# A change to a kernel

A Trainium2 kernel in raw Bass. Each change is traced through the code before it is run; then its result is given, and at the end why.

## The inputs

From the reference program:

~~~python
D_MODEL = 1024
BATCH = 1
SEQ = 512
DEPTH = 1
N_HEADS = 8
HEAD_DIM = 64
ATTN_WIDTH = N_HEADS * HEAD_DIM
IDX_HEADS = 4
IDX_DIM = 64
TOPK_MAX = 256
Q_BLOCK = 128
POOL_WINDOWS = (2, 4, 8, 16)
POOL_GROUPS = 4
POOL_GROUP_DIM = 128
POOL_WIDTH = POOL_GROUPS * POOL_GROUP_DIM
D_FF = 2816
CONV_WIDTH = 3
EPS = 1e-6
N_MOD = 6
IN_SIZES = (ATTN_WIDTH, ATTN_WIDTH, ATTN_WIDTH,
            IDX_HEADS * IDX_DIM, IDX_DIM, IDX_HEADS,
            POOL_WIDTH,
            D_MODEL, D_MODEL)
IN_TOTAL = sum(IN_SIZES)
kernel_name = "hybrid_dsa_pool_convffn_block"
_drawn_inputs = setup_inputs
def setup_inputs(seed: int = 0) -> dict:
    key = jax.random.key(seed)
    ks = jax.random.split(key, 20)
    f = jnp.float32
    D = D_MODEL
    nrm = lambda k, shape, fan: jax.random.normal(k, shape, f) * (fan ** -0.5)
    return {
        "x": jax.random.normal(ks[0], (BATCH, SEQ, D), f),
        "c": jax.random.normal(ks[1], (BATCH, D), f),
        "w_ada": nrm(ks[2], (DEPTH, D, N_MOD * D), D) * 0.5,
        "b_ada": jax.random.normal(ks[3], (DEPTH, N_MOD * D), f) * 0.02,
        "norm1_g": 1.0 + 0.05 * jax.random.normal(ks[4], (DEPTH, D), f),
        "w_in": nrm(ks[5], (DEPTH, D, IN_TOTAL), D),
        "q_norm_g": 1.0 + 0.05 * jax.random.normal(ks[6], (DEPTH, HEAD_DIM), f),
        "k_norm_g": 1.0 + 0.05 * jax.random.normal(ks[7], (DEPTH, HEAD_DIM), f),
        "w_attn_br": nrm(ks[8], (DEPTH, ATTN_WIDTH, D), ATTN_WIDTH),
        "w_pool_grp": nrm(ks[9], (DEPTH, POOL_GROUPS, POOL_GROUP_DIM, POOL_GROUP_DIM), POOL_GROUP_DIM),
        "pool_scale": 1.0 + 0.1 * jax.random.normal(ks[10], (DEPTH, POOL_WIDTH), f),
        "w_pool_br": nrm(ks[11], (DEPTH, POOL_WIDTH, D), POOL_WIDTH),
        "w_out": nrm(ks[12], (DEPTH, D, D), D),
        "norm2_g": 1.0 + 0.05 * jax.random.normal(ks[13], (DEPTH, D), f),
        "w_up": nrm(ks[14], (DEPTH, D, 2 * D_FF), D),
        "conv_w": nrm(ks[15], (DEPTH, CONV_WIDTH, 2 * D_FF), CONV_WIDTH),
        "conv_b": jax.random.normal(ks[16], (DEPTH, 2 * D_FF), f) * 0.02,
        "w_down": nrm(ks[17], (DEPTH, D_FF, D), D_FF),
    }
def setup_inputs(seed=0):
    import zlib
    import numpy as np
    out = dict(_drawn_inputs(seed))
    spreads = {}
    factors = {'norm1_g': 3.005,
     'q_norm_g': 8.0,
     'k_norm_g': 8.0,
     'pool_scale': 3.569,
     'norm2_g': 3.736,
     'conv_b': 8.0}
    for name, (base, spread) in spreads.items():
        noise = np.random.default_rng([zlib.crc32(name.encode()), seed]).standard_normal(out[name].shape)
        drawn = base * np.exp(spread * noise) if base else spread * noise
        out[name] = __import__('jax').numpy.asarray(drawn.astype(out[name].dtype))
    for name, factor in factors.items():
        out[name] = (out[name] * factor).astype(out[name].dtype)
    return out
~~~

## The kernel

This version passes the check below. Parts that the changes do not touch are left out, as marked.

~~~python
from contextlib import ExitStack
import concourse.bass as bass
from concourse import mybir
F32 = mybir.dt.float32
F32R = mybir.dt.float32r
ALU = mybir.AluOpType
ACT = mybir.ActivationFunctionType
AX_X = mybir.AxisListType.X
P = 128
S, D, FF = 512, 1024, 2816
H, HD = 8, 64
IH = 4
# ... lines 13 to 15 left out
NT = S // P
KD = D // P
KA = H * HD // P
KF = FF // P
NPAIR = H // 2
WINDOWS = (2, 4, 8, 16)
PAD = 16
WU = KD * P
C_Q, C_K, C_V, C_QI, C_KI = 0, 512, 1024, 1536, 1792
C_U = C_KI + HD + IH
C_GA, C_GP = C_U + 512, C_U + 512 + D
# ... lines 27 to 31 left out
NSTAGE = 3
NRING = 3
NBANK = 3
# ... lines 35 to 38 left out
NPAIRS = offset(NT)
STEPS = NT * H
SLOTS = STEPS + 4
# ... lines 42 to 48 stand in the diff
def step_of(t):
    return t // NT ^ 1, ORDER[t % NT]
def filler(t):
    if t >= STEPS:
        return ("ga", (t - STEPS) // 2), "low" if t % 2 else "high"
    kind, p = FILLERS[t // 4]
    return (kind, 2 * p + t // 2 % 2), "low" if t % 2 else "high"
class Schedule:
    def __init__(self):
        self.items = []
        self.units = []
        self.unit = {}
        self.chunk = {}
        self.bank = []
        self.before = []
# ... lines 64 to 67 left out
    def mod(self, j, q):
        self.items.append(("mod", j, q))
        self.mods += 2
        self.last_use.append(("mod", self.mods))
    def load(self, w, columns, k0, k1, names):
        self.items.append(("w", w, columns, k0, k1))
# ... lines 74 to 79 left out
    def opens(self, *named):
        for name, drain in named:
            n = len(self.chunk)
            banks = NBANK - 1 if name[0] in ("gp", "pb") or name in (("mg", NT - 1), ("ga", 0), ("ga", 1)) else NBANK
# ... lines 84 to 93 left out
    def pair(self, w, kind, m, c0, nk, drain):
        self.load(w, (c0 + m * P,), 0, nk, [(kind, m), (kind, m + 1)])
        self.opens(((kind, m), drain), ((kind, m + 1), drain))
def schedule():
# ... lines 98 to 101 left out
    for kind, c0, drain in (("q", C_Q, "dve"), ("k", C_K, "act")):
        for m in range(0, KA, 2):
            s.pair("in", kind, m, c0, KD, drain)
    staged = {}
    for kind, m in (("u", 0), ("u", 1), ("u", 2), ("u", 3), ("v", 0), ("v", 1), ("mg", 0), ("v", 2), ("mg", 1),
                    ("v", 3), ("mg", 2)):
        if kind == "mg":
            s.group(m)
            continue
        if m % 2 == 0:
            s.items.append(("w", "in", ((C_U if kind == "u" else C_V) + m * P,), 0, KD))
            s.last_use.append(None)
            staged[kind] = len(s.items) - 1
        s.units.append((KD, m % 2))
        s.item_of.append(staged[kind])
        s.unit[kind, m] = len(s.units) - 1
        s.opens(((kind, m), "act"))
        if m % 2:
            s.last_use[staged[kind]] = ("unit", len(s.units))
    for n, (kind, p) in enumerate(FILLERS):
        if kind == "gp":
            s.items.append(("w", "in", (C_GP + 2 * p * P,), 0, KD))
            for half in range(2):
                s.units.append((KD, half))
                s.item_of.append(len(s.items) - 1)
                s.unit["gp", 2 * p + half] = len(s.units) - 1
                s.opens((("gp", 2 * p + half), "act"))
                if n == 0 and half == 0:
                    s.group(NT - 1)
# ... lines 131 to 144 stand in the diff
    for m in range(0, KD, 2):
        for k0 in range(0, KF, KD):
            k1 = min(k0 + KD, KF)
# ... lines 148 to 151 left out
def build_layer(nc, x, c, w_ada, b_ada, norm1_g, w_in, q_norm_g, k_norm_g, w_attn_br, w_pool_grp, pool_scale,
                w_pool_br, w_out, norm2_g, w_up, conv_w, conv_b, w_down, out):
    sch = schedule()
# ... lines 155 to 159 left out
    ada = w_ada[0].rearrange("(k p) n -> p k n", p=P)
    weights = {
        "in": w_in[0].rearrange("(k p) n -> p k n", p=P),
        "ab": w_attn_br[0].rearrange("(k p) n -> p k n", p=P),
        "pb": w_pool_br[0].rearrange("(k p) n -> p k n", p=P),
# ... lines 165 to 169 left out
    with ExitStack() as ctx:
# ... lines 171 to 181 left out
        stage = place("stage", [P, NSTAGE, 2 * WU], F32)
        ident = place("ident", [P, P], F32)
        ones = place("ones", [P, P], F32)
# ... lines 185 to 187 left out
        csil = place("csil", [P, KD], F32)
        qgain = place("qgain", [P, 1], F32)
        mod = place("mod", [P, 6 * KD], F32)
# ... lines 191 to 193 left out
        tstat = place("tstat", [P, 4, NT], F32)
# ... lines 195 to 206 left out
        def arena(name, shape, dt, kb):
            return place(name, shape, dt, base + int(kb * K1))
# ... lines 209 to 211 left out
        mrow = arena("mrow", [1, D], F32, 32)
        junk = arena("junk", [P, 2, D], F32, 24)
        ada_first = [[place(f"ada{q}_{j}", [P, 2, D], F32,
# ... lines 215 to 243 left out
        macc = arena("macc", [P, D], F32, 103)
        nrm = arena("nrm", [P, 2, S], F32, 97)
        diag = arena("diag", [P, NT, P], F32, 101)
        merged = arena("merged", [P, 2, KD, S], F32R, 16)
        tga = arena("tga", [P, 2, S], F32, 88)
        msum = arena("msum", [P, 2, S], F32, 84)
        sq2 = arena("sq2", [P, 2, S], F32, 80)
        guT = arena("guT", [P, 2, KF, S], F32R, 0)
        ya = arena("ya", [P, 2, S], F32, 88)
        yb = arena("yb", [P, 2, S], F32, 92)
        ost = arena("ost", [P, 2, NT, P], F32, 96)
        banks = [ctx.enter_context(nc.psum_tensor(f"bank{n}", [P, S], F32)) for n in range(8)]
        SC, PT, OB = banks[3:5], banks[5:7], banks[7]
        HEADS = (OB, banks[2])
        def sem(name):
            return ctx.enter_context(nc.semaphore(name))
        rows_in = sem("rows_in")
        x_in = sem("x_in")
        wgrp_in = sem("wgrp_in")
        ada_in = [[sem(f"ada_in{q}_{j}") for j in range(2)] for q in range(KD // 2)]
        stage_in = [sem(f"stage_in{n}") for n in range(NSTAGE)]
        stored = [sem(f"stored{n}") for n in range(2)]
        consts = sem("consts")
        vecs = sem("vecs")
        high = sem("high")
        low = sem("low")
        used = sem("used")
# ... lines 271 to 280 left out
        mean_ok = sem("mean_ok")
        root_ok = sem("root_ok")
# ... lines 283 to 288 stand in the diff
        mod_col = sem("mod_col")
        mod_ok = sem("mod_ok")
# ... lines 291 to 331 left out
        pair_lo = sem("pair_lo")
# ... lines 333 to 336 left out
        x2_sum = sem("x2_sum")
# ... lines 338 to 347 left out
            def did(self, ins, signal=None):
                signal = self.step if signal is None else signal
                self.n[id(signal)] = self.n.get(id(signal), 0) + 1
                ins.then_inc(signal, 1)
                self.last = (signal, self.n[id(signal)])
                return self.last
# ... lines 354 to 358 left out
        def await_chunk(eng, name):
            eng.wait_ge(used, sch.unit[name] + 1)
# ... lines 361 to 370 left out
        for n, item in enumerate(sch.items):
            slot_total[n % NSTAGE] += 16 * (len(item[2]) if item[0] == "w" else 1)
            landed.append(slot_total[n % NSTAGE])
        def await_item(eng, n):
            eng.wait_ge(stage_in[n % NSTAGE], landed[n])
        def unit_source(n):
            nk, part = sch.units[n]
            item = sch.item_of[n]
# ... lines 379 to 390 left out
        def _(sp):
            def load_item(n):
                item = sch.items[n]
                if n >= NSTAGE:
                    kind, count = sch.last_use[n - NSTAGE]
                    sp.wait_ge({"mod": mod_sum, "unit": low}[kind], count)
                slot = stage[:, n % NSTAGE, :]
                if item[0] == "mod":
                    _, j, q = item
                    sp.dma_start(slot.rearrange("p (k n) -> p k n", k=2), ada[:, 2 * q:2 * q + 2, j * D:(j + 1) * D]
                                 ).then_inc(stage_in[n % NSTAGE], 16)
                    return
                _, w, columns, k0, k1 = item
                if len(columns) == 2:
                    for part, c0 in enumerate(columns):
                        sp.dma_start(slot[:, part * WU:(part + 1) * WU].rearrange("p (k n) -> p k n", n=P),
                                     weights[w][:, k0:k1, c0:c0 + P]).then_inc(stage_in[n % NSTAGE], 16)
# ... lines 408 to 410 left out
                sp.dma_start(slot[:, 0:(k1 - k0) * wide].rearrange("p (k n) -> p k n", n=wide),
                             weights[w][:, k0:k1, c0:c0 + wide]).then_inc(stage_in[n % NSTAGE], 16)
            def load_first(q, j):
                sp.dma_start(ada_first[q][j][:, :, :], ada[:, 2 * q:2 * q + 2, j * D:(j + 1) * D]
                             ).then_inc(ada_in[q][j], 16)
            sp.dma_start(crow[:, :], c[0].rearrange("(k p) -> k p", p=P)).then_inc(c_in, 16)
            for t in range(NT):
                sp.dma_start(xn[:, t, :], x[0, t * P:(t + 1) * P, :]).then_inc(x_in, 16)
            load_first(0, 0)
            for r, src in ((V_ADA, b_ada), (V_NORM1, norm1_g), (V_NORM2, norm2_g), (V_POOL, pool_scale)):
                v = src[0].rearrange("(k p) -> k p", p=P)
                sp.dma_start(rows[r:r + v.shape[0], 0, :], v).then_inc(rows_in, 16)
            load_first(0, 1)
            for r, src in ((V_Q, q_norm_g), (V_K, k_norm_g)):
                for half in range(2):
                    sp.dma_start(rows[r:r + 1, 0, half * HD:(half + 1) * HD], src).then_inc(rows_in, 16)
            load_first(1, 0)
            taps = conv_w[0].rearrange("j (m p) -> (j m) p", p=P)
            sp.dma_start(rows[:, 1, :], taps[0:P, :]).then_inc(rows_in, 16)
            sp.dma_start(rows[0:TAPS * 2 * KF - P, 2, :], taps[P:TAPS * 2 * KF, :]).then_inc(rows_in, 16)
            sp.dma_start(rows[TAPS * 2 * KF - P:(TAPS + 1) * 2 * KF - P, 2, :],
                         conv_b[0].rearrange("(m p) -> m p", p=P)).then_inc(rows_in, 16)
            sp.dma_start(wgrp[:, :, :], w_pool_grp[0].rearrange("g c d -> c g d")).then_inc(wgrp_in, 16)
            for q in range(1, KD // 2):
                for j in range(2):
                    if (q, j) != (1, 0):
                        load_first(q, j)
            for n in range(len(sch.items)):
                load_item(n)
            for m in range(KD):
                sp.wait_ge(out_ok, m + 1)
                sp.dma_start(out_v[:, :, m * P:(m + 1) * P], ost[:, m % 2, :, :]).then_inc(stored[m % 2], 16)
            for n in range(2):
                sp.wait_ge(stored[n], 16 * (KD // 2))
        @block.gpsimd
        def _(pool):
# ... lines 447 to 449 left out
            pool.memset(ones[:, :], 1.0).then_inc(consts, 1)
# ... lines 451 to 466 left out
            def low_parts(upto):
                while summed[0] < upto:
                    n = summed[0]
                    pool.wait_ge(high, n + 1)
                    if n >= NRING:
                        pool.wait_ge(used, n - NRING + 1)
# ... lines 473 to 476 left out
            def window_sums(g):
# ... lines 478 to 483 left out
                src, have = u[g % 2], 1
                while have < WINDOWS[g]:
                    if have > 1:
                        pool.wait_ge(w_step, adds[0])
                    dst = wsum[0] if src is not wsum[0] else wsum[1]
                    last = 2 * have == WINDOWS[g]
                    ins = pool.tensor_tensor(dst[:, 2 * have - 1:], src[:, 2 * have - 1:],
                                             src[:, have - 1:PAD + S - have], ALU.add)
# ... lines 492 to 496 left out
                    src, have = dst, 2 * have
# ... lines 498 to 501 left out
            def k_low(m):
                pool.wait_ge(k_hi, m + 1)
                pool.tensor_tensor(kT[:, 1, m, :], knorm[:, m % 2, :], kT[:, 0, m, :].bitcast(F32),
# ... lines 505 to 510 stand in the diff
            pooled_low(0)
            window_sums(1)
            k_low(0)
            through(("v", 0))
# ... lines 515 to 517 left out
            through(("v", 1))
            k_low(2)
            k_low(3)
            window_sums(3)
            through(("v", 3))
# ... lines 523 to 528 stand in the diff
            me = Progress(act, act_step)
            made = [0]
            def high_parts(upto):
                while made[0] < min(upto, len(sch.units)):
# ... lines 533 to 535 left out
                    else:
                        await_item(act, sch.item_of[n])
                    if n >= NRING:
                        act.wait_ge(used, n - NRING + 1)
                        act.wait_ge(low, n - NRING + 1)
                    me.did(act.activation(unit_split(n, 0), unit_source(n), ACT.Copy), high)
                    made[0] += 1
            def chunk(name):
                await_chunk(act, name)
                high_parts(sch.unit[name] + 1 + NRING)
            def store_copy(m):
# ... lines 547 to 549 left out
                me.did(act.activation(ost[:, m % 2, :, :], PT[m % 2][:, :].rearrange("p (t f) -> p t f", t=NT),
                                      ACT.Copy), out_ok)
            act.wait_ge(c_t, 1)
            me.did(act.activation(csil[:, :], banks[2][:, 0:KD], ACT.Silu), c_silu)
# ... lines 554 to 565 left out
            for half in range(2):
                act.wait_ge(mod_first, 1)
                me.did(act.activation(mrow[:, half * S:(half + 1) * S], banks[half][0:1, :], ACT.Copy), mod_row)
            high_parts(NRING)
            def h_high(which, shift):
                act.wait_ge(mod_ok, shift + (2 if shift == 0 else 1))
# ... lines 572 to 591 left out
            for n in range(2 * KA):
                kind, m = ("q", n) if n < KA else ("k", n - KA)
# ... lines 594 to 602 left out
                else:
                    me.did(act.activation(kraw[:, m, :], bank(name)[:, :], ACT.Copy), drained["act"])
# ... lines 605 to 612 left out
            def v_raw(m):
# ... lines 614 to 616 left out
                me.did(act.activation(vraw[:, m % 2, :], bank(("v", m))[:, :], ACT.Copy), drained["act"])
# ... lines 618 to 622 left out
            def k_spread(m):
                src = stat[:, 2, :].rearrange("p (t h) -> p t h", h=2 * H)[:, :, H + 2 * m:H + 2 * m + 2]
# ... lines 625 to 633 left out
            def u_raw(g):
# ... lines 635 to 637 left out
                me.did(act.activation(u[g % 2][:, PAD:PAD + S], bank(("u", g))[:, :], ACT.Copy), drained["act"])
            def pooled_high(g):
                act.wait_ge(p_ok, g + 1)
                if g >= 2:
                    act.wait_ge(used, sch.unit["mg", g - 2] + 1)
# ... lines 643 to 682 left out
            for t in range(SLOTS):
# ... lines 684 to 699 left out
                if 2 <= t < STEPS + 2:
# ... lines 701 to 706 left out
                    me.did(act.activation(pT[:, t % 2, 0, 0:n], PT[t % 2][:, 0:n], ACT.Copy), pt_hi)
# ... lines 708 to 718 left out
            def merged_high(m):
                act.wait_ge(m_ok, m + 1)
                me.did(act.activation(merged[:, 0, m, :], msum[:, m % 2, :], ACT.Copy, scale=0.5), m_hi)
            for m in range(0, KD, 2):
# ... lines 723 to 725 left out
                for n in (m, m + 1):
                    chunk(("ab", n))
                    merged_high(n)
            for m in range(KD):
                chunk(("wo", m))
                await_drained(act, ("wo", m))
                if m >= 2:
                    act.wait_ge(x2_sum, m - 1)
                me.did(act.activation(sq2[:, m % 2, :], xT[:, m, :], ACT.Square), x2_sq)
            act.wait_ge(mean_ok, 2)
            me.did(act.activation(tstat[:, 2, :], tstat[:, 1, :], ACT.Sqrt), root_ok)
            h_high(1, 3)
            def last_tap(kind, m, y):
                col = m if kind == "ua" else KF + m
                chunk((kind, m))
                me.did(act.activation(y[:, m % 2, :], bank((kind, m))[:, :], ACT.Identity,
                                      bias=conv[:, TAPS * 2 * KF + col:TAPS * 2 * KF + col + 1],
                                      scale=conv[:, (TAPS - 1) * 2 * KF + col:(TAPS - 1) * 2 * KF + col + 1]), y_tap)
            def gu_high(m):
                act.wait_ge(g_ok, m + 1)
                me.did(act.activation(guT[:, 0, m, :], ya[:, m % 2, :], ACT.Copy), gu_hi)
# ... lines 747 to 756 left out
            for m in range(0, KD, 2):
                for n in range(sch.unit["dn", m] - 4, sch.unit["dn", m] + 2):
                    act.wait_ge(used, n + 1)
                    high_parts(n + 1 + NRING)
                    if m and n == sch.unit["dn", m] - 2:
# ... lines 762 to 766 left out
        def _(dve):
# ... lines 768 to 770 left out
            def vectors():
                dve.wait_ge(rows_t, 1)
                me.did(copy_of(vec[:, :], OB[:, 0:V_END]))
                me.did(copy_of(conv[:, 0:P], OB[:, P:2 * P]))
                me.did(copy_of(conv[:, P:(TAPS + 1) * 2 * KF], OB[:, 2 * P:(TAPS + 1) * 2 * KF + P]))
                me.settle()
                me.did(dve.tensor_scalar(qgain[:, :], vec[:, V_Q:V_Q + 1], HD ** -0.5, None, ALU.mult), vecs)
                dve.wait_ge(consts, 11)
                me.did(dve.reciprocal(invn[:, :], invn[:, :]))
            def mod_row_of(j, k):
                q, r = divmod(k, 2)
                if j == 1:
                    if r == 0:
                        dve.wait_ge(ada_in[q][j], 16)
                    row = ada_first[q][j][:, r, :]
                else:
                    item = sch.items.index(("mod", j, q))
                    if r == 0:
                        await_item(dve, item)
                    row = stage[:, item % NSTAGE, r * D:(r + 1) * D]
# ... lines 791 to 798 stand in the diff
                    me.did(dve.scalar_tensor_tensor(out=macc[:, :], in0=row, scalar=csil[:, k:k + 1],
                                                    in1=macc[:, :], op0=ALU.mult, op1=ALU.add), mod_sum)
            def mod_rows(j, q):
                mod_row_of(j, 2 * q)
                mod_row_of(j, 2 * q + 1)
            def mod_vector(j):
                if j == 0:
                    dve.wait_ge(mod_turn, 1)
# ... lines 807 to 813 stand in the diff
                    me.settle()
                    gain = vec[:, V_NORM1:V_NORM1 + KD] if j == 1 else vec[:, V_NORM2:V_NORM2 + KD]
                    me.did(dve.scalar_tensor_tensor(out=gs[:, j // 4, :], in0=mod[:, j * KD:(j + 1) * KD], scalar=1.0,
                                                    in1=gain, op0=ALU.add, op1=ALU.mult))
            def roots(which):
                me.did(dve.tensor_scalar(tstat[:, 1, :], tstat[:, 0, :], 1.0 / D, EPS, ALU.mult, ALU.add), mean_ok)
                dve.wait_ge(root_ok, which + 1)
                me.did(dve.reciprocal(tstat[:, 3, :], tstat[:, 2, :]))
                me.settle()
                for t in range(NT):
                    last = me.did(dve.tensor_scalar(diag[:, t, :], ident[:, :], tstat[:, 3, t:t + 1], None, ALU.mult),
                                  diag_ok)
            def norm(which, shift):
                dve.wait_ge(root_b, which + 1)
                me.settle()
                def low_part(k):
                    dve.wait_ge(h_hi, which * KD + k + 1)
                    me.did(dve.scalar_tensor_tensor(
                        out=hT[:, 1, k, :], in0=nrm[:, k % 2, :], scalar=mod[:, shift * KD + k:shift * KD + k + 1],
                        in1=hT[:, 0, k, :].bitcast(F32), op0=ALU.add, op1=ALU.subtract), h_lo)
                for k in range(KD):
                    if k >= 2:
                        dve.wait_ge(h_lo, which * KD + k - 1)
                    me.did(dve.scalar_tensor_tensor(out=nrm[:, k % 2, :], in0=xT[:, k, :], scalar=gs[:, which, k:k + 1],
                                                    in1=SC[0][:, :], op0=ALU.mult, op1=ALU.mult), n_ok)
# ... lines 839 to 885 left out
            def top_rounds(n):
                for _ in range(n):
                    src = work if rounds[0] else iscore
# ... lines 889 to 912 left out
            def mixed(g):
                dve.wait_ge(part_hi, 4 + KA + g + 1)
                me.did(dve.scalar_tensor_tensor(out=mix[:, 1, g, :], in0=bank(("mg", g))[:, :],
                                                scalar=vec[:, V_POOL + g:V_POOL + g + 1], in1=mix[:, 0, g, :].bitcast(F32),
                                                op0=ALU.mult, op1=ALU.subtract), drained["dve"])
            def pool_mean(g):
                window = WINDOWS[g]
                src, own, mean = wsum[g % 2], u[g % 2], pmean[g % 2]
# ... lines 921 to 962 left out
            for i in range(1, NT):
                me.did(dve.tensor_scalar(dsel[:, offset(i):offset(i + 1)], row_of(work, i), TAKEN_BELOW, BIG,
                                         ALU.is_gt, ALU.mult))
            me.settle()
            for i in range(1, NT):
                me.did(dve.tensor_tensor(dsel[:, offset(i):offset(i + 1)], dsel[:, offset(i):offset(i + 1)],
                                         dist[:, (NT - 1 - i) * P:S], ALU.add), sel_ok)
            v_low(2)
# ... lines 971 to 978 stand in the diff
                    dve.wait_ge(linear, t + 1)
                    dve.wait_ge(score, t + 1)
                    me.did(dve.tensor_tensor_reduce(logit[:, t % 2, 0:n], logit[:, t % 2, 0:n], SC[t % 2][:, 0:n],
                                                    1.0, TAKEN, ALU.add, ALU.max, smax[:, t:t + 1]), logit_ok)
                    me.settle()
                    r = i * 2 * H + h
                    me.did(dve.tensor_scalar(sbias[:, t:t + 1], smax[:, t:t + 1], stat[:, 2, r:r + 1], -1.0,
                                             ALU.mult, ALU.mult), bias_ok)
                if 1 <= t < STEPS + 1:
# ... lines 988 to 991 left out
                    me.did(dve.tensor_scalar(prob[:, (t - 1) % 2, 0:n], prob[:, (t - 1) % 2, 0:n],
                                             sinv[:, t - 1:t], None, ALU.mult), prob_ok)
                if 2 <= t < STEPS + 2:
                    n = (step_of(t - 2)[1] + 1) * P
                    dve.wait_ge(pt_hi, t - 1)
                    low_of(pT[:, t % 2, 1, 0:n], PT[t % 2][:, 0:n], pT[:, t % 2, 0, 0:n], pt_lo)
                if t >= 11 and t % (2 * NT) == 3:
                    m = t // (2 * NT) - 1
                    dve.wait_ge(pair_hi, m + 1)
                    low_of(qT[:, 1, m, :], HEADS[m % 2][:, :], qT[:, 0, m, :], pair_lo)
                if t == 2:
                    mixed(KA - 1)
                if t and filler(t - 1)[1] == "low" and filler(t - 1)[0][0] == "pb":
                    name = filler(t - 1)[0]
                    m = name[1]
                    await_chunk(dve, name)
                    dve.wait_ge(drained["act"], drained_count[sch.chunk["gp", m]][1])
# ... lines 1009 to 1019 stand in the diff
                                                in1=merged[:, 0, m, :].bitcast(F32), op0=ALU.mult, op1=ALU.subtract),
# ... lines 1021 to 1027 stand in the diff
                    dve.wait_ge(m_lo, m - 1)
                me.did(dve.scalar_tensor_tensor(out=msum[:, m % 2, :], in0=tga[:, m % 2, :], scalar=1.0,
                                                in1=bank(("ab", m))[:, :], op0=ALU.add, op1=ALU.mult), drained["dve"])
                me.settle()
# ... lines 1032 to 1046 stand in the diff
            me.settle()
            roots(1)
            norm(1, 3)
            mod_vector(5)
            def first_taps(kind, m, y):
                col = m if kind == "ua" else KF + m
                dve.wait_ge(y_tap, 2 * m + (1 if kind == "ua" else 2))
                for back in (1, 2):
                    if back == 2:
                        me.settle()
                    w = conv[:, (TAPS - 1 - back) * 2 * KF + col:(TAPS - 1 - back) * 2 * KF + col + 1]
                    me.did(dve.scalar_tensor_tensor(out=y[:, m % 2, back:], in0=bank((kind, m))[:, 0:S - back],
                                                    scalar=w, in1=y[:, m % 2, back:], op0=ALU.mult, op1=ALU.add),
# ... lines 1060 to 1063 left out
            for m in range(KF):
                first_taps("ua", m, ya)
                if m:
                    gu_low(m - 1)
                first_taps("ub", m, yb)
                dve.wait_ge(silu_ok, m + 1)
                me.settle()
                me.did(dve.tensor_tensor(ya[:, m % 2, :], ya[:, m % 2, :], yb[:, m % 2, :], ALU.mult), g_ok)
            gu_low(KF - 1)
            for m in range(KD):
                await_chunk(dve, ("dn", m))
                me.did(dve.scalar_tensor_tensor(out=xT[:, m, :], in0=bank(("dn", m))[:, :],
                                                scalar=mod[:, 5 * KD + m:5 * KD + m + 1], in1=xT[:, m, :],
                                                op0=ALU.mult, op1=ALU.add), drained["dve"])
        @block.tensor
        def _(pe):
            def high_products(n, out_bank, rhs, k0=0, first=True, ks=None):
                hi = unit_split(n, 0)
                pe.wait_ge(high, n + 1)
                for k in ks or range(sch.units[n][0]):
                    for part in range(2):
                        pe.matmul(out_bank[:, :], hi[:, k, :], rhs[:, part, k0 + k, :],
                                  start=first and k == 0 and part == 0, stop=False)
            def low_products(n, out_bank, rhs, k0=0, last=True):
# ... lines 1088 to 1090 left out
                for k in range(nk):
                    mm = pe.matmul(out_bank[:, :], lo[:, k, :], rhs[:, 0, k0 + k, :], start=False,
                                   stop=last and k == nk - 1)
                mm.then_inc(used, 1)
            def product(name, rhs):
                await_bank(pe, name)
                high_products(sch.unit[name], bank(name), rhs)
                low_products(sch.unit[name], bank(name), rhs)
            def first_products(names, which):
                for name in names:
                    await_bank(pe, name)
                    pe.wait_ge(high, sch.unit[name] + 1)
                    pe.wait_ge(low, sch.unit[name] + 1)
                for k in range(KD):
                    pe.wait_ge(h_hi, which * KD + k + 1)
                    for name in names:
                        for part in range(2):
                            pe.matmul(bank(name)[:, :], unit_split(sch.unit[name], part)[:, k, :], hT[:, 0, k, :],
                                      start=k == 0 and part == 0, stop=False)
                    pe.wait_ge(h_lo, which * KD + k + 1)
                    for name in names:
                        mm = pe.matmul(bank(name)[:, :], unit_split(sch.unit[name], 0)[:, k, :], hT[:, 1, k, :],
                                       start=False, stop=k == KD - 1)
                        if k == KD - 1:
                            mm.then_inc(used, 1)
            pe.wait_ge(consts, 11)
            pe.wait_ge(c_in, 16)
            pe.transpose(banks[2][:, 0:KD], crow[:, :], ident[0:KD, 0:KD]).then_inc(c_t, 1)
            pe.wait_ge(x_in, 16 * NT)
            for k in range(KD):
                if k >= 4:
                    pe.wait_ge(x_kept[k % 2], (k - 4) // 2 + 1)
                for t in range(NT):
                    mm = pe.transpose((SC + PT)[k % 4][:, t * P:(t + 1) * P], xn[:, t, k * P:(k + 1) * P],
                                      ident[:, :])
                mm.then_inc(x_t, 1)
            def spread_roots(which):
                pe.wait_ge(diag_ok, NT * (which + 1))
                for t in range(NT):
                    mm = pe.matmul(SC[0][:, t * P:(t + 1) * P], ones[:, :], diag[:, t, :], start=True, stop=True)
                mm.then_inc(root_b, 1)
            def mod_columns(j):
                pe.wait_ge(mod_sum, KD * j)
                if j == 1:
                    pe.wait_ge(vecs, 1)
# ... lines 1136 to 1142 stand in the diff
            pe.wait_ge(rows_in, 16 * ROW_LOADS)
            pe.transpose(OB[:, 0:V_END], rows[0:V_END, 0, :], ident[0:V_END, 0:V_END])
            pe.transpose(OB[:, P:2 * P], rows[:, 1, :], ident[:, :])
            left = (TAPS + 1) * 2 * KF - P
            pe.transpose(OB[:, 2 * P:2 * P + left], rows[0:left, 2, :], ident[0:left, 0:left]).then_inc(rows_t, 1)
            spread_roots(0)
            pe.wait_ge(c_silu, 1)
            for q in range(KD // 2):
                pe.wait_ge(ada_in[q][0], 16)
                for r in range(2):
                    k = 2 * q + r
                    for half in range(2):
                        mm = pe.matmul(banks[half][0:1, :], csil[:, k:k + 1],
                                       ada_first[q][0][:, r, half * S:(half + 1) * S],
                                       start=k == 0, stop=k == KD - 1)
            mm.then_inc(mod_first, 1)
            pe.wait_ge(mod_row, 2)
            for k in range(KD):
                mm = pe.matmul(banks[2][:, k:k + 1], mrow[:, k * P:(k + 1) * P], ones[0:1, 0:1], start=True, stop=True)
            mm.then_inc(mod_turn, 1)
            mod_columns(1)
            pe.wait_ge(mod_ok, 2)
            first_products((("qi", 0), ("qi", 1)), 0)
            product(("kw", 0), hT)
            def wi_turn():
                pe.wait_ge(wi_row, 1)
                for t in range(NT):
                    mm = pe.transpose(OB[:, WC + t * IH:WC + (t + 1) * IH], wiT[0:IH, t * P:(t + 1) * P],
                                      ident[0:IH, 0:IH])
                mm.then_inc(wi_t, 1)
            THREE = ((0, 0), (0, 1), (1, 0))
            def index_dot(n):
# ... lines 1175 to 1180 left out
                for a, b in THREE:
                    mm = pe.matmul(SC[n % 2][:, 0:(i + 1) * P], qiT[r, a, h // 2, i * P:(i + 1) * P],
                                   kiT[r, b, 0:(i + 1) * P], start=(a, b) == (0, 0), stop=a == 1)
                mm.then_inc(i_dot, 1)
            def squares(n):
# ... lines 1186 to 1188 left out
                for t in range(NT):
                    mm = pe.matmul(OB[:, t * 2 * H + 2 * n:t * 2 * H + 2 * n + 2], sq[:, n % 2, t * P:(t + 1) * P],
                                   halves[:, :], start=True, stop=True)
                mm.then_inc(sq_used, 1)
# ... lines 1193 to 1209 left out
            def v_turn(m):
# ... lines 1211 to 1213 left out
                for t in range(NT):
                    mm = pe.transpose(PT[m % 2][:, t * P:(t + 1) * P], vraw[:, m % 2, t * P:(t + 1) * P], ident[:, :])
                mm.then_inc(v_t, 1)
            def k_turn(m):
# ... lines 1218 to 1220 left out
                for t in range(NT):
                    mm = pe.transpose(SC[m % 2][:, t * P:(t + 1) * P], kroot[:, m % 2, t * P:(t + 1) * P], ident[:, :])
                mm.then_inc(kroot_t, 1)
# ... lines 1224 to 1243 left out
            for t in range(SLOTS):
                if t < STEPS:
                    h, i = step_of(t)
                    r = slice((h % 2) * HD, (h % 2 + 1) * HD)
                    if t % (2 * NT) == 0:
                        pe.wait_ge(k_lo, h // 2 + 1)
                    if t < 2:
# ... lines 1251 to 1259 stand in the diff
                    mm.then_inc(score, 1)
                if 2 <= t < STEPS + 2:
                    i = step_of(t - 2)[1]
# ... lines 1263 to 1265 left out
                    for j in range(i + 1):
                        mm = pe.transpose(PT[t % 2][:, j * P:(j + 1) * P], prob[:, t % 2, j * P:(j + 1) * P],
                                          ident[:, :])
                    mm.then_inc(prob_t, 1)
                if filler(t):
# ... lines 1271 to 1273 left out
                    (high_products if part == "high" else low_products)(
                        sch.unit[name], bank(name), mix if name[0] == "pb" else hT)
                if 3 <= t < STEPS + 3:
# ... lines 1277 to 1279 left out
                    if (t - 3) % (2 * NT) == 0:
# ... lines 1281 to 1283 left out
                        if pair > 1:
                            pe.wait_ge(pair_lo, pair - 1)
                    for j in range(i + 1):
                        for a, b in THREE:
                            v = vS[:, j, a, 2 * pair:2 * pair + 2, :].rearrange("p h d -> p (h d)")
                            mm = pe.matmul(HEADS[pair % 2][0:m, i * P:(i + 1) * P], v[:, 0:m],
                                           pT[:, (t - 1) % 2, b, j * P:(j + 1) * P],
                                           start=j == 0 and (a, b) == (0, 0), stop=j == i and a == 1)
# ... lines 1292 to 1298 stand in the diff
                        product(("ga", n), hT)
                if m == 0:
                    pe.wait_ge(pair_lo, NPAIR)
                for n in (m, m + 1):
                    product(("ab", n), qT)
# ... lines 1304 to 1320 stand in the diff
                if m == 0:
                    first_products((("ua", 0), ("ub", 0)), 1)
                else:
                    product(("ua", m), hT)
                    product(("ub", m), hT)
                if m == 0:
                    mod_columns(5)
            def out_turn(m):
                pe.wait_ge(drained["dve"], drained_count[sch.chunk["dn", m]][1])
                if m >= 2:
                    pe.wait_ge(out_ok, m - 1)
                for t in range(NT):
                    mm = pe.transpose(PT[m % 2][:, t * P:(t + 1) * P], xT[:, m, t * P:(t + 1) * P], ident[:, :])
                mm.then_inc(out_t, 1)
            for m in range(0, KD, 2):
                n = sch.unit["dn", m] - 4
                for k0 in range(0, KF, KD):
                    pe.wait_ge(gu_lo, min(k0 + KD, KF))
                    for half in range(2):
                        if k0 == 0:
                            await_bank(pe, ("dn", m + half))
                        high_products(n, bank(("dn", m + half)), guT, k0, k0 == 0)
                        low_products(n, bank(("dn", m + half)), guT, k0, k0 + KD >= KF)
# ... lines 1344 to 1370 left out
~~~

## The check

Each version is built for the chip and then run in the instruction-level simulator with its race detector on. The run must end, and the outputs must be finite and agree with the reference within bounds. A version can fail by a data race, a semaphore race, a deadlock, NaN or inf, wrong values, a read of memory that it has not written, or a refusal by the build. The simulator fills memory that was never written with NaN and refuses most reads of bytes that still belong to an earlier tile.

## Change 1, to the kernel above

~~~diff
--- before.py
+++ after.py
@@ -42,7 +42,6 @@
 ORDER = (0, 3, 1, 2)
 FILLERS = (("gp", 0), ("gp", 1), ("pb", 0), ("gp", 2), ("pb", 1), ("gp", 3), ("pb", 2), ("pb", 3))
 MC, WC = 480, NT * 2 * H
-MOD2_SLOT = 2 * KD + 2
 ROW_LOADS = 11
 def index_steps(n):
     return range(3 * (n - 1), 3 * n) if 1 <= n <= (NT - 1) * IH // 3 else ()
@@ -131,14 +130,15 @@
             s.last_use.append(("unit", len(s.units)))
         else:
             s.pair("pb", "pb", 2 * p, 0, KA, "dve")
-        s.mod(2 + n // 4, n % 4)
+        if n % 2:
+            s.mod(2, n // 2)
     for p in range(KD // 2):
         s.pair("in", "ga", 2 * p, C_GA, KD, "act")
-        s.mod(4, p)
+        s.mod(3, p)
         s.pair("ab", "ab", 2 * p, 0, KA, "dve")
     for p in range(KD // 2):
         s.pair("out", "wo", 2 * p, 0, KD, "dve")
-        s.mod(5, p)
+        s.mod(4, p)
     for m in range(KF):
         s.load("up", (m * P, FF + m * P), 0, KD, [("ua", m), ("ub", m)])
         s.opens((("ua", m), "dve"), (("ub", m), "dve"))
@@ -283,6 +283,7 @@
         diag_ok = sem("diag_ok")
         root_b = sem("root_b")
         mod_sum = sem("mod_sum")
+        mod_term = sem("mod_term")
         mod_first = sem("mod_first")
         mod_row = sem("mod_row")
         mod_turn = sem("mod_turn")
@@ -505,6 +506,23 @@
                                    ALU.subtract).then_inc(k_lo, 1)
             def through(name):
                 low_parts(sch.unit[name] + 1)
+            def mod_rows(j, q):
+                item = sch.items.index(("mod", j, q))
+                await_item(pool, item)
+                if q == 0:
+                    pool.wait_ge(used, sch.unit["mg", 2] + 1)
+                    pool.wait_ge(mod_col, j - 1)
+                for r in range(2):
+                    k = 2 * q + r
+                    row = stage[:, item % NSTAGE, r * D:(r + 1) * D]
+                    c_k = csil[:, k:k + 1].to_broadcast([P, D])
+                    pool.wait_ge(mod_sum, KD * (j - 1) + k)
+                    if k == 0:
+                        pool.tensor_tensor(macc[:, :], row, c_k, ALU.mult).then_inc(mod_sum, 1)
+                    else:
+                        pool.tensor_tensor(row, row, c_k, ALU.mult).then_inc(mod_term, 1)
+                        pool.wait_ge(mod_term, k)
+                        pool.tensor_tensor(macc[:, :], macc[:, :], row, ALU.add).then_inc(mod_sum, 1)
             through(("u", 2))
             window_sums(0)
             through(("u", 3))
@@ -523,6 +541,10 @@
             pooled_low(2)
             through(("gp", 0))
             pooled_low(3)
+            for n, (kind, p) in enumerate(FILLERS):
+                through((kind, 2 * p + 1))
+                if n % 2:
+                    mod_rows(2, n // 2)
             low_parts(len(sch.units))
         @block.scalar
         def _(act):
@@ -791,8 +813,6 @@
                 if k == 0:
                     if j > 1:
                         dve.wait_ge(mod_col, j - 1)
-                    if j == 2:
-                        dve.wait_ge(used, sch.unit["mg", 2] + 1)
                     me.did(dve.tensor_scalar(macc[:, :], row, csil[:, 0:1], None, ALU.mult), mod_sum)
                 else:
                     dve.wait_ge(mod_sum, KD * (j - 1) + k)
@@ -807,7 +827,7 @@
                     src = banks[2][:, 0:KD]
                 else:
                     dve.wait_ge(mod_col, j)
-                    src = (SC[0] if j == 2 else OB)[:, MC:MC + KD]
+                    src = OB[:, MC:MC + KD]
                 me.did(dve.tensor_tensor(mod[:, j * KD:(j + 1) * KD], src,
                                          vec[:, V_ADA + j * KD:V_ADA + (j + 1) * KD], ALU.add), mod_ok)
                 if j in (1, 4):
@@ -971,8 +991,6 @@
             mixed(2)
             v_low(3)
             for t in range(SLOTS):
-                if t == MOD2_SLOT:
-                    mod_vector(2)
                 if t < STEPS:
                     h, i = step_of(t)
                     n = (i + 1) * P
@@ -1009,11 +1027,7 @@
                     me.did(dve.scalar_tensor_tensor(out=ypool[:, m, :], in0=ypool[:, m, :], scalar=1.0,
                                                     in1=bank(name)[:, :], op0=ALU.add, op1=ALU.mult),
                            drained["dve"])
-                if t % 2 and t < MOD2_SLOT - 2:
-                    mod_row_of(2, t // 2)
-                if t == MOD2_SLOT or t % 2 and 0 < t - MOD2_SLOT < 2 * KD - 1:
-                    mod_row_of(3, (t - MOD2_SLOT + 1) // 2)
-            mod_vector(3)
+            mod_vector(2)
             def merged_low(m):
                 dve.wait_ge(m_hi, m + 1)
                 me.did(dve.scalar_tensor_tensor(out=merged[:, 1, m, :], in0=msum[:, m % 2, :], scalar=0.5,
@@ -1021,7 +1035,7 @@
                        m_lo)
             for m in range(KD):
                 if m % 2 == 0:
-                    mod_rows(4, m // 2)
+                    mod_rows(3, m // 2)
                 await_chunk(dve, ("ab", m))
                 dve.wait_ge(drained["act"], drained_count[sch.chunk["ga", m]][1])
                 if m >= 2:
@@ -1032,15 +1046,16 @@
                 me.did(dve.tensor_tensor(msum[:, m % 2, :], msum[:, m % 2, :], ypool[:, m, :], ALU.add), m_ok)
                 if m:
                     merged_low(m - 1)
-            mod_vector(4)
             merged_low(KD - 1)
+            mod_vector(3)
             for m in range(KD):
                 if m % 2 == 0:
-                    mod_rows(5, m // 2)
+                    mod_rows(4, m // 2)
                 await_chunk(dve, ("wo", m))
                 me.did(dve.scalar_tensor_tensor(out=xT[:, m, :], in0=bank(("wo", m))[:, :],
                                                 scalar=mod[:, 2 * KD + m:2 * KD + m + 1], in1=xT[:, m, :],
                                                 op0=ALU.mult, op1=ALU.add), drained["dve"])
+            mod_vector(4)
             dve.wait_ge(x2_sum, KD)
             me.did(dve.tensor_reduce(tstat[:, 0, :], OB[:, 0:KD * NT].rearrange("p (m t) -> p t m", t=NT), AX_X,
                                      ALU.add))
@@ -1136,7 +1151,7 @@
                 else:
                     pe.wait_ge(mod_ok, j)
                 for k in range(KD):
-                    mm = pe.matmul((SC[0] if j == 2 else OB)[:, MC + k:MC + k + 1], macc[:, k * P:(k + 1) * P], ones[:, 0:1],
+                    mm = pe.matmul(OB[:, MC + k:MC + k + 1], macc[:, k * P:(k + 1) * P], ones[:, 0:1],
                                    start=True, stop=True)
                 mm.then_inc(mod_col, 1)
             pe.wait_ge(x_kept[0], KD // 2)
@@ -1251,9 +1266,6 @@
                         pe.wait_ge(kn_ok, KA)
                     else:
                         pe.wait_ge(logit_ok, t - 1)
-                    if t == MOD2_SLOT:
-                        mod_columns(2)
-                        pe.wait_ge(mod_ok, 3)
                     for a, b in THREE:
                         mm = pe.matmul(SC[t % 2][:, 0:(i + 1) * P], qT[r, a, h // 2, i * P:(i + 1) * P],
                                        kT[r, b, h // 2, 0:(i + 1) * P], start=(a, b) == (0, 0), stop=a == 1)
@@ -1292,7 +1304,8 @@
                     mm.then_inc(pv_ok, 1)
                 if t == 1:
                     group(KA - 1)
-            mod_columns(3)
+            pe.wait_ge(pair_lo, NPAIR - 1)
+            mod_columns(2)
             for m in range(0, KD, 2):
                 for n in (m, m + 1):
                     if m:
@@ -1304,17 +1317,18 @@
             def token_squares(m):
                 pe.wait_ge(x2_sq, m + 1)
                 if m == 0:
-                    pe.wait_ge(mod_ok, 5)
+                    pe.wait_ge(mod_ok, 4)
                 for t in range(NT):
                     mm = pe.matmul(OB[:, m * NT + t:m * NT + t + 1], sq2[:, m % 2, t * P:(t + 1) * P], ones[:, 0:1],
                                    start=True, stop=True)
                 mm.then_inc(x2_sum, 1)
-            mod_columns(4)
+            mod_columns(3)
             pe.wait_ge(m_lo, KD)
             for m in range(KD):
                 product(("wo", m), merged)
                 if m:
                     token_squares(m - 1)
+            mod_columns(4)
             token_squares(KD - 1)
             spread_roots(1)
             for m in range(KF):
~~~

### Trace

1. Hunks in order.
 - `MOD2_SLOT` is removed.
 - Schedule: the filler mods become `s.mod(2, n // 2)` on odd n, the ga loop gets `s.mod(3, p)`, and the wo loop gets `s.mod(4, p)` instead of `s.mod(5, p)`.
 - A semaphore `mod_term` is added.
 - Pool gains `mod_rows` (stage, csil, macc, mod_sum, mod_term), called between filler low parts.
 - DVE loses the j == 2 wait and the SC[0] source; PE loses the SC[0] target.
 - DVE loses both slot-loop row blocks and `mod_vector(2)` at the slot. It now runs vector 2 after the loop, rows 3 in the ab loop, vector 3 after `merged_low(KD - 1)`, rows 4 in the wo loop, then vector 4.
 - PE: `mod_columns(2)` moves after the slot loop behind `pair_lo`, 3 before wo, 4 before the last `token_squares`. The guard of `token_squares(0)` becomes `mod_ok` 4.

2. `MOD2_SLOT`: every printed use (the DVE slot test, the two row tests, the PE slot test) is deleted in the same diff, so no name is left dangling.

3. Schedule of j = 2. FILLERS has 8 entries, so odd n = 1, 3, 5, 7 gives q = 0, 1, 2, 3. Four items of two k rows make 8 rows, which is KD. Each `s.mod` appends its item, adds 2 to `mods` and records a last use. The four items come after fillers 1, 3, 5 and 7, which is where Pool calls `mod_rows(2, n // 2)`.

4. Pool operands. `tensor_tensor` on `row`, `c_k` and `macc` touches SBUF only and no PSUM, so the engine can reach all of it. csil is written by ACT before the j = 1 rows, and Pool first waits `mod_sum` ≥ 8, which DVE raises from products that read csil.

5. Pool ordering. At k = 0 it waits `mod_sum` ≥ 8, then writes macc and raises it to 9. At k = 1 it waits 9, multiplies the stage row in place (mod_term 1), waits `mod_term` ≥ 1, adds, and raises 10. At k = 7 it waits 15 and `mod_term` 7, then raises 16. Both same-engine dependences have waits. The add that reads the stage row is what signals `mod_sum`, and SP's reload waits for that count.

6. Does Pool overwrite macc while PE still reads it for j = 1? `pool.wait_ge(mod_col, j - 1)` is `mod_col` ≥ 1, raised by the last matmul of `mod_columns(1)`. The removed DVE wait on `("mg", 2)` reappears as `pool.wait_ge(used, sch.unit["mg", 2] + 1)`, so arena reuse keeps its fence.

7. `mod_columns(2)` on PE. It writes OB columns 480 to 487, and OB is HEADS[0], holding pairs 0 and 2. `pe.wait_ge(pair_lo, NPAIR - 1)` is 3, so the DVE low pass over pair 2 is done, and that pass itself waited on `pair_hi`. Pair 3 is in banks[2]. `mod_sum` ≥ 16 is met by Pool, and `mod_ok` ≥ 2 by vectors 0 and 1. `mod_vector(2)` waits `mod_col` 2 and raises `mod_ok` to 3.

8. j = 3. DVE row 0 waits `mod_col` ≥ 2, so macc is free. Rows 0 to 7 take `mod_sum` to 24. PE runs `mod_columns(3)` after the ab products, with `mod_ok` ≥ 3 and `mod_sum` ≥ 24. DVE reaches `mod_vector(3)` after the last `merged_low`, and PE's wait on `m_lo` comes after its columns. No cycle forms. The wo drain uses mod vector 2, already made, and `h_high(1, 3)` waits `mod_ok` ≥ 4, which vector 3 supplies.

9. j = 4. DVE rows in the wo loop wait `mod_col` ≥ 3 and take `mod_sum` to 32. PE's `mod_columns(4)` follows `token_squares(6)`, with `mod_sum` ≥ 32 and `mod_ok` ≥ 4. The last rows are issued at m = 6, before that drain, so nothing there waits on PE's later work. `mod_vector(4)` comes after the drain of wo 7.

10. Does anything order `mod_vector(4)` before `token_squares(7)`? DVE reads OB columns 480 to 487 after `mod_col` 4. PE then writes OB columns 28 to 31 after `pe.wait_ge(x2_sq, m + 1)`, that is 8. ACT's square needs the wo 7 drain, which precedes `mod_vector(4)` on DVE but does not follow it. The `mod_ok` wait in `token_squares` stands only under `m == 0` and asks for 4. So the two accesses to one bank are unordered. The Trainium skill's PSUM page says a TensorE write and a VectorE read in one bank and quadrant collide even at disjoint columns. Whether they meet depends on timing: the square of a 512-column row stands before the PE write, while the read needs only eight one-column matmuls first.

11. j = 5. PE still has `if m == 0: mod_columns(5)` in the up loop, and DVE still has `mod_vector(5)` after `norm(1, 3)`. `mod_columns(5)` begins with `pe.wait_ge(mod_sum, KD * j)`, which is 40. Who raises `mod_sum` past 32?

12. Count of `mod_sum`: j = 1 gives 8, Pool j = 2 makes 16, DVE j = 3 makes 24, DVE j = 4 makes 32. Before the change, `mod_rows(5, m // 2)` in the wo loop gave the last 8. That line became `mod_rows(4, m // 2)`, and no call with 5 replaces it. `s.mod(5, p)` likewise became `s.mod(4, p)`. The up loop holds only `s.load` and `s.opens`, and the DVE code from `roots(1)` to the tap loop has no row calls.

13. Can omitted lines supply j = 5? Omitted lines are the same in the passing version, where the visible calls for j = 2 to 5 plus the 8 rows of j = 1 already make 40. A hidden set would be a second pass over j = 5. The printed DVE flow around `mod_vector(5)` leaves no place for it before the wait.

14. Consequence. PE stops after the first up products with `mod_sum` at 32. DVE stops in `mod_vector(5)` at `dve.wait_ge(mod_col, j)` with `mod_col` at 4, before any `first_taps`. ACT and SP then starve in the up loop. No instruction ahead of either wait can raise the count.

15. Weighing. The OB overlap of step 10 comes earlier in time but is a disjoint-column overlap that depends on timing. The missing eight increments stop every schedule. The forecast is a hang at `mod_columns(5)`, with a bank race as the alternative first report.

Verdict before the run: it deadlocks (chance of passing: 2 in 100).

### Result

The version failed with a data race.

~~~text
PsumBankConflict: PSUM bank conflict (core 0): DVE READ(bank7) and the earlier PE WRITE(bank7) both use PSUM bank 7, partitions 0-31, and nothing orders them: the earlier instruction is PE instruction #1884 and engine DVE is only synchronized with PE instructions through #1880.
Prior Instruction I-5679 :  PE Matmult out=[dt.float32@bank7_set+31:[[512, 128], [1, 1]]] in=[dt.float32@ones_53_set:[[128, 128], [1, 1]], dt.float32@sq2_122_set+896:[[1024, 128], [1, 128]]] start_tensor_calc=True stop_tensor_calc=True tile_size=(128, 128) tile_position=(0, 0)  update:S[x2_sum]++1
Current Instruction I-3031 : DVE TensorTensor wait:S[mod_col]>=4 out=[dt.float32@mod_59_set+32:[[48, 128], [1, 8]]] in=[dt.float32@bank7_set+480:[[512, 128], [1, 8]], dt.float32@vec_55_set+32:[[70, 128], [1, 8]]] op=AluOpType.add  update:S[mod_ok]++1
~~~

## Trying a fix

Step 10 found this: DVE I-3031, waiting `mod_col` 4, reads bank7 columns 480-487 unordered with PE #1884, the `token_squares(7)` write of column 31; DVE knows PE through #1880. PE must await `mod_ok` 5. The same patch supplies the j = 5 rows that step 12 found missing.

~~~diff
--- before.py
+++ after.py
@@ -143,4 +143,6 @@
         s.load("up", (m * P, FF + m * P), 0, KD, [("ua", m), ("ub", m)])
         s.opens((("ua", m), "dve"), (("ub", m), "dve"))
+        if m < KD // 2:
+            s.mod(5, m)
     for m in range(0, KD, 2):
         for k0 in range(0, KF, KD):
@@ -1063,5 +1065,4 @@
             roots(1)
             norm(1, 3)
-            mod_vector(5)
             def first_taps(kind, m, y):
                 col = m if kind == "ua" else KF + m
@@ -1078,4 +1079,8 @@
                 low_of(guT[:, 1, m, :], ya[:, m % 2, :], guT[:, 0, m, :], gu_lo)
             for m in range(KF):
+                if m < KD // 2:
+                    mod_rows(5, m)
+                if m == KD // 2:
+                    mod_vector(5)
                 first_taps("ua", m, ya)
                 if m:
@@ -1330,4 +1335,5 @@
                     token_squares(m - 1)
             mod_columns(4)
+            pe.wait_ge(mod_ok, 5)
             token_squares(KD - 1)
             spread_roots(1)
@@ -1338,5 +1344,5 @@
                     product(("ua", m), hT)
                     product(("ub", m), hT)
-                if m == 0:
+                if m == KD // 2 - 1:
                     mod_columns(5)
             def out_turn(m):
~~~

`mod_ok` 5 follows the DVE read, so the last token squares come after it. Four items in the up loop bring `mod_sum` to 40 before `mod_columns(5)` at m = 3, and the vector is made at m = 4, before any `dn` drain. The third up load now waits for the first j = 5 rows, which DVE issues before its first tap. The left-out ACT order around `silu_ok` is the main risk; a pass is likely. Chance of passing: 83 in 100.

The patched version passed the check.

The pass confirms that the patched version orders the pair and ends with right values; it was not run on a chip. `pe.wait_ge(mod_ok, 5)` cures the race and gives up any overlap of `token_squares(7)` with the `mod_vector(4)` read. "PE must await `mod_ok` 5" is too strong, since another bank for the columns would also separate the two. The j = 5 hunks were not tested alone; the forecast names left-out ACT order as a risk.

## Why change 1 failed

The deciding rule, from the message and the Trainium skill's PSUM page, is same bank and quadrant, even at disjoint columns. In the first kernel, `mod_vector(4)` stood before the wo loop and `pe.wait_ge(mod_ok, 5)` held every token square behind it. The change moved the vector after the loop and lowered the wait to 4.

The second fault rests on a count: a wait needs increments that some instruction supplies. The four items and row calls for j = 5 supply the last eight of `mod_sum`.

If the two accesses met on a chip, it would raise `PSUM_COLLISION` and the read could return wrong data (not run).

The trace in hindsight. Step 10 found the exact pair. Step 15 went wrong in ranking it below the hang: "a disjoint-column overlap that depends on timing". That assumed the accesses have to coincide before the check objects. The message objects because "nothing orders them", and that missing order is fixed by the printed code. The fault also lies ahead of `mod_columns(5)` in PE's stream, so a run could meet it before the hang.

Step 10's hint that the read would come early was likewise no defence: the message lists the PE write as the earlier instruction.

The hang of steps 11 to 14 is sound on recount: `mod_sum` reaches 32 and `mod_columns(5)` needs 40. No run showed it, since the race stopped the failing version first. The patched version adds the j = 5 items and rows, and moves `mod_columns(5)` to m = 3 and `mod_vector(5)` to m = 4.

To carry over. When a PSUM access or a guard on it is moved, check it against each access that another engine makes to the same bank and quadrant: waits must order the two, one way or the other. Rank a missing order by where it is met, not by whether the two accesses seem likely to coincide.
